# A change to a kernel

A Trainium2 kernel in raw Bass. Each change is traced through the code before it is run; then its result is given, and at the end why.

## The inputs

From the reference program:

~~~python
D_MODEL = 1024
BATCH = 1
SEQ = 512
DEPTH = 1
CHUNK = 64
Q_BLOCK = 128
MIX_WIDTH = D_MODEL
POOL_WIDTH = MIX_WIDTH // 2
POOL_WINDOWS = (2, 4, 8, 16)
POOL_GROUPS = len(POOL_WINDOWS)
POOL_GROUP_DIM = POOL_WIDTH // POOL_GROUPS
ATTN_WIDTH = MIX_WIDTH - POOL_WIDTH
DIFF_HEAD_DIM = 64
V_HEAD_DIM = 2 * DIFF_HEAD_DIM
N_DIFF_HEADS = ATTN_WIDTH // V_HEAD_DIM
IN_WIDTH = POOL_WIDTH + 3 * ATTN_WIDTH
D_FF = 2816
CONV_WIDTH = 3
ROPE_THETA = 10000.0
EPS = 1e-6
PLE_DIM = 256
ATT_HEADS = 8
ATT_HEAD_DIM = 64
KV_LATENT = 128
IDX_HEADS = 8
IDX_HEAD_DIM = 64
TOPK_MAX = 256
ATT_SCALE = ATT_HEAD_DIM ** -0.5
IDX_W_SCALE = (IDX_HEADS ** -0.5) * (IDX_HEAD_DIM ** -0.5)
REL_BUCKETS = 32
REL_MAX_DIST = 128
HG_HEADS = 4
HG_KEY_DIM = 128
HG_VAL_DIM = 128
ATT_WIDTH = ATT_HEADS * ATT_HEAD_DIM
IDX_Q_WIDTH = IDX_HEADS * IDX_HEAD_DIM
HG_KW = HG_HEADS * HG_KEY_DIM
HG_VW = HG_HEADS * HG_VAL_DIM
N_IN = sum(IN_SPLITS)
_drawn_inputs = setup_inputs
def setup_inputs(seed=0):
    out = dict(first_inputs(seed))
    for name, value in second_inputs(seed + 1).items():
        if name != "x":
            out[name + "_2"] = value
    return out
def setup_inputs(seed=0):
    import zlib
    import numpy as np
    out = dict(_drawn_inputs(seed))
    spreads = {}
    factors = {'lambda_k2': 6.949,
     'conv_b': 2.762,
     'rel_bias_2': 4.572,
     'kv_norm_g_2': 3.614,
     'kidx_norm_g_2': 3.128,
     'b_gate_2': 8.0,
     'ffn2_pre_g_2': 2.889,
     'ffn2_post_g_2': 4.305,
     'ple_pre_g_2': 18.262,
     'hgrn_lb_2': 3.087,
     'hgrn_norm_g_2': 4.877,
     'ple_post_g_2': 3.143}
    for name, (base, spread) in spreads.items():
        noise = np.random.default_rng([zlib.crc32(name.encode()), seed]).standard_normal(out[name].shape)
        drawn = base * np.exp(spread * noise) if base else spread * noise
        out[name] = __import__('jax').numpy.asarray(drawn.astype(out[name].dtype))
    for name, factor in factors.items():
        out[name] = (out[name] * factor).astype(out[name].dtype)
    return out
~~~

## The kernel

This version passes the check below. Parts that the changes do not touch are left out, as marked.

~~~python
from contextlib import ExitStack
import numpy as np
import concourse.bass as bass
from concourse import mybir
F32 = mybir.dt.float32
F32R = mybir.dt.float32r
I32 = mybir.dt.int32
ALU = mybir.AluOpType
ACT = mybir.ActivationFunctionType
AX_X = mybir.AxisListType.X
P = 128
T = 512
D = 1024
DC = D // P
FF = 2816
FC = FF // P
# ... lines 17 to 30 left out
DOWN_CHUNKS = FC // 2
SLOT = DOWN_CHUNKS * P
SLOTS = 4
# ... lines 34 to 36 left out
PARAMS = {}
_at = 0
for _name, _n in (("norm_mix_g", 8), ("norm_ffn_g", 8), ("norm_final_g", 8), ("pool_scale", 4),
# ... lines 40 to 44 left out
    PARAMS[_name] = (_at, _n)
# ... lines 46 to 53 left out
STAGES = (("proj1", 16, DC), ("wo", DC, DC), ("up1", 2 * FC, DC), ("down1", 2 * DC, DOWN_CHUNKS),
          ("up2", 2 * FC, DC), ("down2", 2 * DC, DOWN_CHUNKS), ("proj2", len(TILES2), DC),
          ("branch", 2 * DC, 4), ("out", DC, DC),
          ("up3", 2 * FC, DC), ("down3", 2 * DC, DOWN_CHUNKS), ("pproj", 2, DC), ("ple", DC, DC))
UNIT = {}
_at = 0
for _name, _n, _c in STAGES:
    UNIT[_name] = (_at, _n, _c)
# ... lines 62 to 68 stand in the diff
    for rate in rates:
        pieces, left = [], min(rate, end - at)
        while left:
            n = min(left, DC - at % DC)
            pieces.append((at // DC, at % DC, at % DC + n))
            at, left = at + n, left - n
        steps.append(pieces)
    assert at == end, (at, end)
    return steps
def closed(pieces):
    return [t for t, _, end in pieces if end == DC]
# ... lines 80 to 88 left out
TILE = {}
_uses = [0] * BANKS
def _tile(name, i, bank_):
    TILE[name, i] = (bank_, _uses[bank_])
    _uses[bank_] += 1
def _tiles(name, first, end, over=BANKS, start=0):
    for i in range(first, end):
        _tile(name, i, start + i % over)
_tiles("proj1", 0, 16, 3)
_tiles("attn", 0, HEADS, 1, 3)
_tiles("wo", 0, DC)
_tiles("up1", 0, 2 * FC)
_tiles("down1", 0, DC)
_tiles("up2", 0, 2 * FC)
_tiles("down2", 0, DC)
_tiles("proj2", 0, TILES2.index("gate0"))
_tiles("proj2", TILES2.index("gate0"), len(TILES2), 2)
_tiles("olat", 0, DSA_HEADS, 2, 2)
_tiles("hgrn", 0, HEADS, 2, 2)
_tiles("branch", 0, 2 * DC)
_tiles("out", 0, DC)
_tiles("up3", 0, 2 * FC)
_tiles("down3", 0, DC)
_tiles("pproj", 0, DC)
_tiles("ple", 0, DC)
# ... lines 114 to 170 left out
SQUARE = {n: 8 * i for i, n in enumerate(
# ... lines 172 to 214 left out
def two_blocks(nc, ins, spill, bias_rows, out):
    with ExitStack() as ctx:
# ... lines 217 to 220 left out
        def placer(start, end):
            at = [start]
            def put(name, shape, dtype=F32):
                size = (int(np.prod(shape[1:])) * 4 + 31) // 32 * 32
# ... lines 225 to 232 left out
        raw = keep("raw", [P, SLOTS, SLOT])
        w_lo = placer(raw_at, keep.at[0])("w_lo", [P, SLOTS, SLOT], F32R)
        w_hi = keep("w_hi", [P, SLOTS, SLOT], F32R)
# ... lines 236 to 240 left out
        h_hi = keep("h_hi", [P, FC, T], F32R)
        h_lo = keep("h_lo", [P, FC, T], F32R)
# ... lines 243 to 246 left out
        sum_sq = keep("sum_sq", [P, T])
        sq = keep("sq", [P, 2, T])
# ... lines 249 to 255 left out
        val = keep("val", [P, T])
# ... lines 257 to 344 left out
        def tile_bank(stage, i):
            return bank[TILE[stage, i][0]]
        def aux_bank(*name):
            return bank[BANKS + AUX[name] % AUX_BANKS]
        def tile_sem(stage, i):
            return bank_free[TILE[stage, i][0]]
        def tile_read(stage, i):
            return tile_sem(stage, i), TILE[stage, i][1] + 1
        def tile_done(stage, i):
            per_tile = 2 if stage.startswith("down") else 1
            return unit_done, UNIT[stage][0] + per_tile * (i + 1)
# ... lines 356 to 364 left out
        unit_high = sem("unit_high")
        unit_split = sem("unit_split")
        unit_done = sem("unit_done")
# ... lines 368 to 377 left out
        sq_ready = sem("sq_ready")
        sum_added = sem("sum_added")
        head_sq = sem("head_sq")
        chunk_ready = sem("chunk_ready")
# ... lines 382 to 403 left out
        high_done = sem("high_done")
        silu_ready = sem("silu_ready")
        gate_ready = sem("gate_ready")
        hidden_ready = sem("hidden_ready")
# ... lines 408 to 435 left out
        def _(sp):
            def load_unit(src, u, slot, size):
                sp.dma_start(raw[:, slot, 0:size], src).then_inc(raw_loaded[slot], 16)
            def load_stage(name):
                first, n, blocks = UNIT[name]
                src = ins["w_" + name]
                size = blocks * P
# ... lines 443 to 446 left out
                if loops:
                    with sp.Fori(0, loops) as it:
                        for j in range(SLOTS):
                            u = first + straight + j
                            sp.wait_ge(unit_done, u - SLOTS + 1 + it * SLOTS)
                            unit = src[bass.ds(it * SLOTS + (straight + j), 1), :, :]
                            load_unit(unit.rearrange("u p m -> (u p) m"), u, u % SLOTS, size)
                for i in range(straight + loops * SLOTS, n):
                    u = first + i
                    sp.wait_ge(unit_done, u - SLOTS + 1)
# ... lines 457 to 465 left out
            for name, n, _ in STAGES:
# ... lines 467 to 472 left out
        def _(pool):
            def split_unit(u, size, it=0, per_loop=0):
                slot, half = u % SLOTS, u % SLOTS
# ... lines 476 to 491 stand in the diff
                if loops > 1:
                    with pool.Fori(0, loops) as it:
                        for j in range(SLOTS):
                            split_unit(first + start + j, size, it, SLOTS)
                    start += SLOTS * loops
                for i in range(start, end):
                    split_unit(first + i, size)
            def split_for(t):
                u = UNIT["proj2"][0] + t + 3
                split_unit(u, BLOCKS_OF[u] * P)
            def make_diff(e):
# ... lines 503 to 508 left out
                src = run[:, h % 2, max(0, l - 6), :].rearrange("p (n c) -> p n c", c=2 * b)
                to = diff[:, e % 2, :].rearrange("p (n c) -> p n c", c=2 * b)
                mid = src[:, :, b - 1:b].broadcast_to([P, T // (2 * b), b])
                ins_ = pool.tensor_tensor(to[:, :, 0:b], mid, src[:, :, 0:b], ALU.subtract)
# ... lines 513 to 525 stand in the diff
            for a in range(DSA_STEPS + 4):
                if a < DSA_STEPS:
                    h, i = a // QB, a % QB
                    end, first_col = (i + 1) * P, (QB - 1 - i) * P
# ... lines 530 to 536 left out
                    pool.tensor_tensor(bias_mask[a % 2][:, 0:end], t_bias[:, h % 2, first_col:first_col + end],
                                       score[i][:, :], ALU.add).then_inc(bias_mask_ready, 1)
                if a >= 3:
                    for t in closed(FILL2[a - 3]):
                        split_for(t)
            make_diff(0)
# ... lines 543 to 555 stand in the diff
            def wait(pair):
                pe.wait_ge(pair[0], pair[1])
            def wait_bank(stage, i, turn=0):
                number, former = TILE[stage, i]
                if former:
                    pe.wait_ge(bank_free[number], former + turn)
            def unit_blocks(u, n, dst, chunk_at, hi, lo, first, last, it=0, per_loop=0, ready=None,
                            units=1):
                half = u % SLOTS
                pe.wait_ge(unit_split, u + 1 + it * per_loop)
                for c in range(n):
# ... lines 567 to 569 left out
                    wh, wl = w_hi[:, half, c * P:(c + 1) * P], w_lo[:, half, c * P:(c + 1) * P]
# ... lines 571 to 573 left out
                if units:
                    step.then_inc(unit_done, units)
            def project(stage, i, ready=None, hi=a_hi, lo=a_lo):
                first, _, blocks = UNIT[stage]
                wait_bank(stage, i)
                unit_blocks(first + i, blocks, tile_bank(stage, i), 0, hi, lo, True, True, ready=ready)
            def fill(stage, pieces):
                for t, c0, c1 in pieces:
                    u, dst = UNIT[stage][0] + t, tile_bank(stage, t)
                    if c0 == 0:
                        wait_bank(stage, t)
                        pe.wait_ge(unit_split, u + 1)
# ... lines 586 to 591 left out
                    if c1 == DC:
                        step.then_inc(unit_done, 1)
# ... lines 594 to 606 left out
            def sum_x(name):
                pe.wait_ge(sum_added, SQUARE[name] + DC)
                stat_bank_free(name)
                sum_columns(sum_sq).then_inc(total_ready, 1)
            def sum_head(group, h):
# ... lines 612 to 614 left out
                sum_columns(sq[:, h % 2, :], QB * h).then_inc(total_ready if h == HEADS - 1 else head_summed, 1)
# ... lines 616 to 657 left out
            def down(stage, turn):
# ... lines 659 to 670 left out
                wait(tile_read("proj1", t))
# ... lines 672 to 748 left out
                    first_tiles("proj2", "mixpre")
# ... lines 750 to 760 left out
                        wait(tile_read("proj2", 2))
# ... lines 762 to 773 left out
                        wait(tile_read("proj2", 7 + m // 2))
# ... lines 775 to 779 left out
                        wait(tile_read("proj2", 11 + m))
# ... lines 781 to 788 left out
                        wait(tile_read("proj2", 3 + h // 2))
# ... lines 790 to 878 left out
            for i, units in [(0, 1), (2, 0), (1, 1), (3, 2)] + [(i, 1) for i in range(4, 2 * DC)]:
                first = UNIT["branch"][0]
                wait_bank("branch", i)
                chunks = 4 * (i % 2)
                unit_blocks(first + i, 4, tile_bank("branch", i), chunks, a_hi, a_lo, True, True,
                            ready=(act_ready, SPLIT["y"] + chunks) if i < 2 else None, units=units)
# ... lines 885 to 894 left out
            for i in range(DC):
                dst, u = tile_bank("pproj", i), UNIT["pproj"][0] + i // 4
                wait_bank("pproj", i)
                pe.wait_ge(unit_split, u + 1)
# ... lines 899 to 906 left out
                step.then_inc(unit_done if i % 4 == 3 else head_ready, 1)
            total_x("post2")
            first_tiles("ple", "plepre")
# ... lines 910 to 913 left out
        def _(act):
            fn = nc.scalar.activation
            def wait(pair):
                act.wait_ge(pair[0], pair[1])
            def unit_high_part(u, it=0, per_loop=0):
                if u >= LAST_UNIT:
                    return
                slot, size = u % SLOTS, BLOCKS_OF[u] * P
                act.wait_ge(raw_loaded[slot], 16 * (u // SLOTS + 1) + it * (16 * per_loop // SLOTS))
                fn(w_hi[:, slot, 0:size], raw[:, slot, 0:size], ACT.Copy).then_inc(unit_high, 1)
            def units_done(v, it=0, per_loop=0):
                act.wait_ge(unit_done, v + it * per_loop)
                if v + 2 not in EARLY:
                    unit_high_part(v + 2, it, per_loop)
            def tile_finished(stage, i):
# ... lines 929 to 934 stand in the diff
                if q >= 2:
                    act.wait_ge(sum_added, q - 1)
                fn(sq[:, q % 2, :], src, ACT.Square).then_inc(sq_ready, 1)
# ... lines 938 to 941 left out
            def square_head(group, h, src):
                if h >= 2:
                    act.wait_ge(head_summed, h - 1 + (3 if group == "hgrn" else 0))
                fn(sq[:, h % 2, :], src[:, h, :], ACT.Square).then_inc(head_sq, 1)
            def high(c, dst):
                act.wait_ge(chunk_ready, c + 1)
                fn(dst, chunk[:, c % 2, :], ACT.Copy).then_inc(hi_ready, 1)
# ... lines 949 to 959 stand in the diff
            def highs(stage, first=0, n=DC, dst=a_hi):
                for k in range(first, first + n):
# ... lines 962 to 968 stand in the diff
                              (onehot[:, :], "c_onehot"), (rel[:, :], "rel")):
                src = ins[name].rearrange("p (g c) -> p g c", g=4) if name == "c_count" else ins[name]
                act.dma_start(dst, src).then_inc(const1_loaded, 16)
# ... lines 972 to 978 left out
            for k in range(DC):
                if k in START_UNITS:
                    unit_high_part(START_UNITS.index(k))
# ... lines 982 to 990 left out
            def keep_tile1(t):
                tile_finished("proj1", t)
# ... lines 993 to 998 left out
                fn(unrot[:, r % 2, :], tile_bank("proj1", t)[:, :], ACT.Copy).then_inc(tile_sem("proj1", t), 1)
# ... lines 1000 to 1007 left out
            for a in range(ATT_STEPS + 2):
# ... lines 1009 to 1026 left out
                if 1 <= a <= ATT_STEPS:
                    act.wait_ge(aux_ready, AUX["turn", a - 1] + 1)
                    n = ((a - 1) % QB + 1) * P
                    fn(attn_t[:, (a - 1) % 2, 0:n], aux_bank("turn", a - 1)[:, 0:n], ACT.Copy).then_inc(
                        aux_sem("turn", a - 1), 1)
# ... lines 1032 to 1043 left out
                if a >= 2 and (a - 2) % QB == QB - 1:
                    h = (a - 2) // QB
                    act.wait_ge(head_ready, h + 1)
                    fn(o1[:, h, :], tile_bank("attn", h)[:, :], ACT.Copy).then_inc(tile_sem("attn", h), 1)
                    wait(tile_read("attn", h))
                    if h == 0:
                        act.wait_ge(sum_added, DC)
                    square_head("head", h, o1)
                if a == ATT_STEPS:
                    highs("mix1", 0, 4)
            unit_high_part(UNIT["wo"][0] + 3)
# ... lines 1055 to 1061 stand in the diff
                scaled_high("norm_ffn_g", k)
            take_root("norm2", D)
            def silu_pairs(i, it=0, per_loop=0):
                first = UNIT["up1"][0]
                for j in (i, i + 1):
                    units_done(first + 2 * j + 1, it, 2 * per_loop)
                    units_done(first + 2 * j + 2, it, 2 * per_loop)
                    act.wait_ge(gate_ready, j + 1 + it * per_loop)
                    fn(silu[:, :], gate[:, :], ACT.Silu).then_inc(silu_ready, 1)
            silu_pairs(0)
            with act.Fori(0, FC // 2 - 2) as it:
# ... lines 1073 to 1079 stand in the diff
            def silus(stage, turn):
                first = UNIT[stage][0]
                slots = [gate, silu]
                def one(i, it=0, per_loop=0):
                    if i:
                        units_done(first + 2 * i + 1, it, 2 * per_loop)
                    act.wait_ge(tile_sem(stage, 2 * i), TILE[stage, 2 * i][1] + 1 + it * (2 * per_loop // BANKS))
                    fn(slots[i % 2][:, :], slots[i % 2][:, :], ACT.Silu).then_inc(silu_ready, 1)
                    if i:
                        units_done(first + 2 * i + 2, it, 2 * per_loop)
                one(0)
                one(1)
                with act.Fori(0, FC // 2 - 2) as it:
                    one(2, it, 2)
                    one(3, it, 2)
                one(FC - 2)
# ... lines 1096 to 1114 left out
            def keep_gate(n):
                s = SPILLED["gate"] + n - TILES2.index("gate0")
                tile_finished("proj2", n)
                act.wait_ge(spill_out[s % 2], 16 * (s // 2))
                fn(spill_slot[s % 2][:, :], tile_bank("proj2", n)[:, :], ACT.Copy).then_inc(tile_sem("proj2", n), 1)
                wait(tile_read("proj2", n))
                act.dma_start(spill[s], spill_slot[s % 2][:, :]).then_inc(spill_out[s % 2], 16)
            for n, name in enumerate(TILES2[:LEAD2]):
# ... lines 1123 to 1127 left out
                    tile_finished("proj2", n)
                if kind in ("ckv", "kidx"):
                    wait(tile_read("proj2", n))
                    fn(sq[:, n, :], (ckv_raw, kidx_raw)[n][:, :], ACT.Square).then_inc(head_sq, 1)
                elif kind in SPILLED:
                    s = SPILLED[kind] + t
                    wait(tile_read("proj2", n))
# ... lines 1135 to 1265 left out
            def open_gates(m):
                act.wait_ge(gates_scaled, m + 1)
                for n in range(2):
                    slot = gates_in[:, 2 * (m % 2) + n, :]
# ... lines 1270 to 1272 left out
                tile_finished("branch", 2 * m)
                tile_finished("branch", 2 * m + 1)
# ... lines 1275 to 1288 left out
            for i in range(DC):
# ... lines 1290 to 1293 left out
                fn(p_proj[:, i, :], tile_bank("pproj", i)[:, :], ACT.Copy).then_inc(tile_sem("pproj", i), 1)
# ... lines 1295 to 1297 left out
            for i in range(DC + 1):
                if i < DC:
                    if i >= 2:
                        tile_finished("ple", i)
                    wait(tile_read("ple", i))
# ... lines 1303 to 1307 left out
        def _(dve):
            v = nc.vector
            steps = [0]
            def step(ins_, it=0, per_loop=0):
                steps[0] += 1
                ins_.then_inc(dve_step, 1)
                dve.wait_ge(dve_step, steps[0] + (it * per_loop if per_loop else 0))
            def wait(pair):
                dve.wait_ge(pair[0], pair[1])
# ... lines 1317 to 1329 left out
            def norm_heads(group, src, g, before):
                invert(group, HEADS * QB)
                make_diagonal()
                for h in range(HEADS):
# ... lines 1334 to 1340 left out
                    if h:
                        dve.wait_ge(chunk_ready, c)
                    v.scalar_tensor_tensor(chunk[:, c % 2, :], src[:, h, :], g(h), rstd[:, :], ALU.mult,
                                           ALU.mult).then_inc(chunk_ready, 1)
                    made(c)
                low(before + HEADS - 1, a_lo[:, 3 + HEADS, :], a_hi[:, 3 + HEADS, :])
            def rsqrt(name):
                invert(name)
                make_diagonal()
                take_rstd(name)
            def low(c, dst, hi):
                dve.wait_ge(hi_ready, c + 1)
                v.tensor_tensor(dst, chunk[:, c % 2, :], hi.bitcast(F32), ALU.subtract).then_inc(act_ready, 1)
            def made(c):
                dve.wait_ge(chunk_ready, c + 1)
# ... lines 1356 to 1367 stand in the diff
                c0 = SPLIT[stage]
                for k in range(DC + 1):
                    if k < DC:
                        slot_free(c0 + k)
                        v.scalar_tensor_tensor(chunk[:, (c0 + k) % 2, :], x[:, k, :], prm(g, k), rstd[:, :],
                                               ALU.mult, ALU.mult).then_inc(chunk_ready, 1)
# ... lines 1374 to 1376 left out
            def add_square(stage, k):
                q = SQUARE[stage] + k
                dve.wait_ge(sq_ready, q + 1)
                if k == 0:
                    v.tensor_copy(sum_sq[:, :], sq[:, q % 2, :]).then_inc(sum_added, 1)
# ... lines 1382 to 1395 stand in the diff
                    if k < DC:
                        if last_read is not None:
                            wait(last_read(k))
# ... lines 1399 to 1401 left out
                                                    ALU.mult, ALU.mult))
                        v.tensor_tensor(x[:, k, :], x[:, k, :], chunk[:, k % 2, :], ALU.add).then_inc(signal, 1)
                    if k and square_stage:
# ... lines 1405 to 1410 stand in the diff
            v.memset(neg_row[:, 64:P], 0.0)
            step(v.memset(one_row[:, :], 1.0))
            dve.wait_ge(par_loaded, 16)
            for k in range(DC):
                scaled_low("norm1", "norm_mix_g", k)
                add_square("norm1", k)
            dve.sem_inc(chunk_ready, DC)
            for name, factor in (("attn_norm_g", 1.0 - LAM_INIT), ("ffn1_post_g", 0.5), ("ffn2_post_g", 0.5)):
                first, n = PARAMS[name]
# ... lines 1420 to 1425 left out
            step(v.tensor_scalar(turns[:, :], angle[:, :], float(1 / (2 * np.pi)), ROUND, ALU.mult, ALU.add))
# ... lines 1427 to 1431 left out
            v.tensor_scalar(cos[:, :], cos[:, :], -1.0, float(np.pi / 2), ALU.mult, ALU.add).then_inc(trig_in, 1)
            step(v.tensor_tensor(lam_in[:, 0:3:2, :], lam_in[:, 0:3:2, :], lam_in[:, 1:4:2, :], ALU.mult))
            v.tensor_reduce(small[:, 1:3], lam_in[:, 0:3:2, :], AX_X, ALU.add).then_inc(lam_sum, 1)
            lb = PARAMS["hgrn_lb0"][0]
            v.tensor_tensor(small[:, 32:36], par[:, lb:lb + 4], par[:, lb + 4:lb + 8], ALU.subtract).then_inc(
# ... lines 1437 to 1443 left out
            def take_tile1(t):
# ... lines 1445 to 1447 left out
                wait(tile_done("proj1", t))
# ... lines 1449 to 1454 left out
                v.tensor_tensor(dst, tile_bank("proj1", t)[:, :], rstd[:, :], ALU.mult).then_inc(
                    tile_sem("proj1", t), 1)
            def rotate(t):
                _, r = aux_of_tile1(t)
                raw_q = unrot[:, r % 2, :]
                dst = (q1, k1)[r % 2][:, r // 2, :]
                wait(tile_read("proj1", t))
# ... lines 1462 to 1468 left out
                v.tensor_tensor(dst, dst, rope_a[:, :], ALU.add).then_inc(rope_done, 1)
                dve.wait_ge(rope_done, r + 1)
            def pool_difference(t):
                g = TILES1[t][1]
                w = WINDOWS[g]
                wait(tile_read("proj1", t))
# ... lines 1475 to 1483 left out
                v.tensor_tensor(diff_[:, 0:w], rope_a[:, 0:w], token[:, 0:w], ALU.subtract).then_inc(pool_ready, 1)
# ... lines 1485 to 1491 left out
            for a in range(ATT_STEPS + 1):
# ... lines 1493 to 1501 left out
                if a:
# ... lines 1503 to 1506 left out
                    if b >= 2:
                        dve.wait_ge(aux_ready, AUX["turn", b - 2] + 1)
# ... lines 1509 to 1513 left out
                    v.scalar_tensor_tensor(attn[:, b % 2, 0:end], p0, small[:, 16 + s:17 + s], p1, ALU.mult,
                                           ALU.add).then_inc(attn_ready, 1)
# ... lines 1516 to 1526 left out
            for g in range(4):
# ... lines 1528 to 1530 left out
                step(v.tensor_scalar(chunk[:, c % 2, :], aux_bank("pool", g)[:, :], prm("pool_scale", g), None,
                                     ALU.mult))
                dve.sem_inc(aux_sem("pool", g), 1)
# ... lines 1534 to 1544 stand in the diff
                dve.wait_ge(bias_out[n], 16 * (DSA_HEADS // 2))
# ... lines 1546 to 1563 stand in the diff
                                                    ALU.mult, ALU.add), it, per)
                        step(v.scalar_tensor_tensor(dst[:, 2:T], b[:, 0:T - 2], tap("conv_w0", i), dst[:, 2:T],
# ... lines 1566 to 1580 stand in the diff
                if k < DC:
                    v.scalar_tensor_tensor(x[:, k, :], x[:, k, :], prm("norm_final_g", k), rstd[:, :], ALU.mult,
# ... lines 1583 to 1618 stand in the diff
            def take_tile2(n):
                name = TILES2[n]
                kind, t = name.rstrip("0123456789"), int(name[len(name.rstrip("0123456789")):] or 0)
                wait(tile_done("proj2", n))
# ... lines 1623 to 1627 left out
                elif kind == "qa":
# ... lines 1629 to 1631 left out
                elif kind == "i":
# ... lines 1633 to 1638 left out
                v.tensor_tensor(dst, tile_bank("proj2", n)[:, :], rstd_mix[:, :], ALU.mult).then_inc(
                    tile_sem("proj2", n), 1)
            def norm_keys(name):
# ... lines 1642 to 1644 left out
                wait(tile_read("proj2", n))
# ... lines 1646 to 1655 left out
            def index_step(s):
# ... lines 1657 to 1662 left out
                else:
                    v.scalar_tensor_tensor(score[i][:, :], relu[:, s % 2, 0:w], widx[:, i, h:h + 1],
                                           score[i][:, :], ALU.mult, ALU.add).then_inc(relu_used, 1)
# ... lines 1666 to 1729 left out
            def make_keys(h):
# ... lines 1731 to 1734 left out
                v.tensor_scalar(hf[:, s, :], hf[:, s, :], small[:, 40 + h:41 + h], small[:, 36 + h:37 + h],
                                ALU.mult, ALU.add).then_inc(f_ready, 1)
                dve.wait_ge(f_ready, h + 1)
                v.tensor_scalar(hk[:, s, :], hf[:, s, :], -1.0, 1.0, ALU.mult, ALU.add).then_inc(k_ready, 1)
# ... lines 1739 to 1763 left out
            def split_for(t):
                u = UNIT["proj2"][0] + t + 3
                size = BLOCKS_OF[u] * P
                dve.wait_ge(unit_high, u + 1)
                dve.wait_ge(unit_split, u)
                v.tensor_tensor(w_lo[:, u % SLOTS, 0:size], raw[:, u % SLOTS, 0:size],
                                w_hi[:, u % SLOTS, 0:size].bitcast(F32), ALU.subtract).then_inc(unit_split, 1)
# ... lines 1771 to 1789 left out
                for t in closed(pieces):
                    split_for(t)
            for t in range(4):
# ... lines 1793 to 1798 stand in the diff
                for n in range(2):
                    slot = gates_in[:, 2 * (m % 2) + n, :]
                    scaled = v.tensor_tensor(slot, slot, rstd_mix[:, :], ALU.mult)
# ... lines 1802 to 1808 left out
            for m in range(DC):
                c = SPLIT["merged"] + m
                dve.wait_ge(gates_open, 2 * m + 2)
                for n in range(2):
                    wait(tile_done("branch", 2 * m + n))
                    v.tensor_tensor(gated[:, n, :], gates_in[:, 2 * (m % 2) + n, :],
                                    tile_bank("branch", 2 * m + n)[:, :], ALU.mult).then_inc(
                        tile_sem("branch", 2 * m + n), 1)
                    wait(tile_read("branch", 2 * m + n))
                slot_free(c)
                v.tensor_tensor(chunk[:, c % 2, :], gated[:, 0, :], gated[:, 1, :], ALU.add).then_inc(
                    chunk_ready, 1)
                if m + 1 < DC:
# ... lines 1822 to 1831 stand in the diff
                n = SPLIT["p"] + c
                slot_free(n)
                v.tensor_copy(chunk[:, n % 2, :], pe_in[:, c, :]).then_inc(chunk_ready, 1)
# ... lines 1835 to 1847 stand in the diff
                    dve.wait_ge(ple_open, k)
                    wait(tile_read("pproj", k - 1))
                    v.tensor_tensor(p_proj[:, k - 1, :], p_proj[:, k - 1, :], slots[(k - 1) % 2][:, :],
                                    ALU.mult).then_inc(y_ready, 1)
                    dve.wait_ge(y_ready, k)
                if k >= 2:
                    add_square("plepost", k - 2)
            add_square("plepost", DC - 1)
# ... lines 1856 to 1866 left out
def _layout(i):
    w2 = i["w_in_2"][0]
    at = {}
# ... lines 1870 to 1872 left out
        at[name] = pos
# ... lines 1874 to 1876 left out
        first = at[name] + P * int(tile[len(name):] or 0)
# ... lines 1878 to 1882 left out
    proj1 = np.concatenate([w1[:, first1[kind] + h * P:first1[kind] + (h + 1) * P] for kind, h in TILES1], axis=1)
    up1 = i["w_up"][0]
# ... lines 1885 to 1942 left out
~~~

## The check

Each version is built for the chip and then run in the instruction-level simulator with its race detector on. The run must end, and the outputs must be finite and agree with the reference within bounds. A version can fail by a data race, a semaphore race, a deadlock, NaN or inf, wrong values, a read of memory that it has not written, or a refusal by the build. The simulator fills memory that was never written with NaN and refuses most reads of bytes that still belong to an earlier tile. The race detector takes semaphore waits and drains, with what follows from them, as order. Queue order serves between TensorE's matmuls and transposes, except in the row-tile case below; on another engine it does not order a compute instruction's write after an earlier compute instruction's read, whatever the distance. It also counts as data races, when nothing orders them, two engines on one PSUM bank and 32-partition quadrant, reads included; two matmuls from different row tiles of one tiling mode into one bank and quadrant; and two Pool instructions in which different Q7 cores both read or both write the same 16 partitions, the cores being counted from each operand's start partition. A wait on an engine's compute instruction covers its earlier compute instructions. Most reads of SBUF or PSUM bytes last written under another tensor's name are refused, padding included.

## Change 1, to the kernel above

~~~diff
--- before.py
+++ after.py
@@ -62,7 +62,6 @@
     _at += _n
 START_UNITS = [0, 2, 4]
 EARLY = {UNIT[name][0] + 3 for name in ("proj1", "wo", "up1", "up2", "proj2", "branch", "out", "up3", "ple")}
-POOL_SUMS = {"up2": "pre1", "proj2": "mixpre", "up3": "pre2", "ple": "plepre"}
 BLOCKS_OF = [c for _, n, c in STAGES for _i in range(n)]
 def spread(first_tile, end_tile, rates):
     steps, at, end = [], first_tile * DC, end_tile * DC
@@ -476,16 +475,6 @@
                 hi, lo, src = w_hi[:, half, 0:size], w_lo[:, half, 0:size], raw[:, slot, 0:size]
                 pool.wait_ge(unit_high, u + 1 + it * per_loop)
                 pool.tensor_tensor(lo, src, hi.bitcast(F32), ALU.subtract).then_inc(unit_split, 1)
-            def add_squares(stage):
-                for k in range(1, DC):
-                    q = SQUARE[stage] + k
-                    pool.wait_ge(sq_ready, q + 1)
-                    if k == 1:
-                        pool.tensor_tensor(sum_sq[:, :], sq[:, 0, :], sq[:, 1, :], ALU.add).then_inc(sum_added, 2)
-                    else:
-                        pool.wait_ge(sum_added, q)
-                        pool.tensor_tensor(sum_sq[:, :], sum_sq[:, :], sq[:, q % 2, :], ALU.add).then_inc(
-                            sum_added, 1)
             def split_units(name, start, end):
                 first, size = UNIT[name][0], UNIT[name][2] * P
                 loops = max(0, end - start) // SLOTS
@@ -513,13 +502,9 @@
                 if b <= 32:
                     ins_ = pool.tensor_tensor(to[:, :, b:2 * b], src[:, :, b:2 * b], mid, ALU.subtract)
                 ins_.then_inc(diff_ready, 1)
-            for name, n, _ in STAGES[:6]:
-                split_units(name, 0, min(n, SLOTS))
-                if name in POOL_SUMS:
-                    add_squares(POOL_SUMS[name])
-                split_units(name, SLOTS, n)
-            split_units("proj2", 0, SLOTS)
-            add_squares("mixpre")
+            split_units("proj1", 0, UNIT["proj1"][1])
+            split_units("wo", 0, SLOTS)
+            pool.wait_ge(unit_split, UNIT["proj2"][0] + SLOTS)
             split_units("proj2", SLOTS, LEAD2 + 3)
             pool.wait_ge(const2_loaded, 16 * 3)
             pool.wait_ge(rstd_ready, STAT["kidx"] + 1)
@@ -543,13 +528,6 @@
             for e in range(HGRN_STEPS):
                 if e + 1 < HGRN_STEPS:
                     make_diff(e + 1)
-            pool.wait_ge(unit_split, UNIT["branch"][0] + 3)
-            split_units("branch", 3, 2 * DC)
-            for name, n, _ in STAGES[8:]:
-                split_units(name, 0, min(n, SLOTS))
-                if name in POOL_SUMS:
-                    add_squares(POOL_SUMS[name])
-                split_units(name, SLOTS, n)
         @block.tensor
         def _(pe):
             mm = nc.tensor.matmul
@@ -929,6 +907,12 @@
                 per_tile = 2 if stage.startswith("down") else 1
                 for n in range(per_tile):
                     units_done(UNIT[stage][0] + per_tile * i + n + 1)
+            def last_tile_finished(stage):
+                v = UNIT[stage][0] + UNIT[stage][1]
+                if stage.startswith("down"):
+                    units_done(v - 1)
+                unit_high_part(v + 2)
+                act.wait_ge(unit_done, v)
             def square(stage, k, src, made):
                 q = SQUARE[stage] + k
                 wait(made)
@@ -949,11 +933,12 @@
             def scaled_high(g, k):
                 fn(a_hi[:, k, :], x[:, k, :], ACT.Copy, scale=prm(g, k)).then_inc(hi_ready, 1)
             def scaled_highs(stage, g, before, units):
-                unit_high_part(UNIT[units][0] + 3)
                 for k in range(DC):
                     act.wait_ge(x_ready, before + k + 1)
                     scaled_high(g, k)
                     square(stage, k, x[:, k, :], (x_ready, before + k + 1))
+                    if k == 3:
+                        unit_high_part(UNIT[units][0] + 3)
                 take_root(stage, D)
                 for n in range(2):
                     units_done(UNIT[units][0] + n + 1)
@@ -962,7 +947,10 @@
                     high(SPLIT[stage] + k, dst[:, k, :])
             def keep_branch(stage, square_stage):
                 for k in range(DC):
-                    tile_finished(stage, k)
+                    if k == DC - 1:
+                        last_tile_finished(stage)
+                    else:
+                        tile_finished(stage, k)
                     square(square_stage, k, tile_bank(stage, k)[:, :], tile_done(stage, k))
                     fn(y[:, k, :], tile_bank(stage, k)[:, :], ACT.Copy).then_inc(tile_sem(stage, k), 1)
             for dst, name in ((rot[:, :], "c_rot"), (pool_w[:, :, :], "pool_w"), (count[:, :, :], "c_count"),
@@ -1055,7 +1043,10 @@
             take_root("head", P, HEADS * QB)
             highs("mix1", 4, 4)
             for k in range(DC):
-                tile_finished("wo", k)
+                if k == DC - 1:
+                    last_tile_finished("wo")
+                else:
+                    tile_finished("wo", k)
                 square("norm2", k, x[:, k, :], tile_read("wo", k))
             unit_high_part(UNIT["up1"][0] + 3)
             for k in range(DC):
@@ -1073,7 +1064,10 @@
                 silu_pairs(2, it, 2)
             silu_pairs(FC - 2)
             for k in range(DC):
-                tile_finished("down1", k)
+                if k == DC - 1:
+                    last_tile_finished("down1")
+                else:
+                    tile_finished("down1", k)
                 square("final1", k, x[:, k, :], tile_read("down1", k))
             take_root("final1", D)
             scaled_highs("pre1", "ffn1_pre_g", 0, "up2")
@@ -1356,12 +1350,18 @@
             def slot_free(c):
                 if c >= 2:
                     dve.wait_ge(act_ready, c - 1)
+            def split_unit(u, it=0, per_loop=0):
+                slot, size = u % SLOTS, BLOCKS_OF[u] * P
+                dve.wait_ge(unit_high, u + 1 + it * per_loop)
+                v.tensor_tensor(w_lo[:, slot, 0:size], raw[:, slot, 0:size], w_hi[:, slot, 0:size].bitcast(F32),
+                                ALU.subtract).then_inc(unit_split, 1)
             def scaled_low(stage, g, k):
                 dve.wait_ge(hi_ready, SPLIT[stage] + k + 1)
                 v.scalar_tensor_tensor(a_lo[:, k, :], x[:, k, :], prm(g, k), a_hi[:, k, :].bitcast(F32), ALU.mult,
                                        ALU.subtract).then_inc(act_ready, 1)
-            def scaled_done(stage):
+            def scaled_done(stage, units):
                 dve.sem_inc(chunk_ready, DC)
+                split_unit(UNIT[units][0] + 3)
                 rsqrt(stage)
             def norm_to_split(name, stage, g):
                 rsqrt(name)
@@ -1382,14 +1382,29 @@
                 else:
                     dve.wait_ge(sum_added, q)
                     v.tensor_tensor(sum_sq[:, :], sum_sq[:, :], sq[:, q % 2, :], ALU.add).then_inc(sum_added, 1)
+            def splits_after(stage, k):
+                u = UNIT[stage][0]
+                if stage.startswith("down"):
+                    if k < DC - 1:
+                        split_unit(u + 2 * k + 3)
+                        split_unit(u + 2 * k + 4)
+                elif 0 < k < DC - 1:
+                    split_unit(u + k + 3)
+            def late_splits(stage, k):
+                u = UNIT[stage][0]
+                if stage.startswith("down") and k == DC - 2:
+                    split_unit(u + 2 * DC + 1)
+                    split_unit(u + 2 * DC + 2)
+                if not stage.startswith("down") and k == DC - 1:
+                    split_unit(u + DC + 2)
             def add_tiles(stage, square_stage):
-                for k in range(DC + 1):
-                    if k < DC:
-                        wait(tile_done(stage, k))
-                        v.tensor_tensor(x[:, k, :], x[:, k, :], tile_bank(stage, k)[:, :], ALU.add).then_inc(
-                            tile_sem(stage, k), 1)
-                    if k:
-                        add_square(square_stage, k - 1)
+                for k in range(DC):
+                    wait(tile_done(stage, k))
+                    v.tensor_tensor(x[:, k, :], x[:, k, :], tile_bank(stage, k)[:, :], ALU.add).then_inc(
+                        tile_sem(stage, k), 1)
+                    splits_after(stage, k)
+                    add_square(square_stage, k)
+                    late_splits(stage, k)
             def add_branch(name, g, src, last_read, signal, before, square_stage=None, split=None):
                 rsqrt(name)
                 for k in range(DC + 1):
@@ -1405,6 +1420,7 @@
                         add_square(square_stage, k - 1)
                     if k and split:
                         scaled_low(split[0], split[1], k - 1)
+                        add_square(split[0], k - 1)
             v.memset(pool_in[:, :, 0:PAD], 0.0)
             v.memset(pool_s[:, :, 0:PAD], 0.0)
             v.memset(neg_row[:, 0:64], NEG)
@@ -1534,11 +1550,11 @@
                 dve.sem_inc(chunk_ready, 1)
                 low(c, a_lo[:, g, :], a_hi[:, g, :])
             norm_heads("head", o1, lambda h: prm("attn_norm_g", h), SPLIT["mix1"] + 4)
+            dve.wait_ge(unit_split, UNIT["wo"][0] + SLOTS)
             add_tiles("wo", "norm2")
             for k in range(DC):
                 scaled_low("norm2", "norm_ffn_g", k)
-            dve.sem_inc(chunk_ready, DC)
-            rsqrt("norm2")
+            scaled_done("norm2", "up1")
             def hidden_at(buf, it, j):
                 return buf[:, bass.ds(it * 2 + j, 1), :].rearrange("p k t -> p (k t)")
             for n in range(2):
@@ -1546,18 +1562,19 @@
             first = UNIT["up1"][0]
             per = 14
             b = sq[:, 0, :]
-            at_loop = steps[0]
-            with dve.Fori(0, FC // 2) as it:
+            def conv_pairs(turn, it=0, skip=0):
                 def tap(name, tile):
-                    at = PARAMS[name][0] + tile
+                    at = PARAMS[name][0] + 4 * turn + tile
                     return par[:, bass.ds(it * 4 + at, 1)]
                 for j in range(2):
                     for n, dst in ((0, gate), (1, val)):
                         i = 2 * j + n
-                        dve.wait_ge(unit_done, first + i + 1 + it * 4)
+                        dve.wait_ge(unit_done, first + 4 * turn + i + 1 + it * 4)
                         v.tensor_tensor(b[:, :], tile_bank("up1", i)[:, :], rstd[:, :], ALU.mult).then_inc(
                             tile_sem("up1", i), 1)
-                        dve.wait_ge(tile_sem("up1", i), TILE["up1", i][1] + 1 + it)
+                        dve.wait_ge(tile_sem("up1", i), TILE["up1", i][1] + 1 + turn + it)
+                        if i >= skip:
+                            split_unit(first + 4 * turn + i + 3, it, 4)
                         step(v.tensor_scalar(dst[:, :], b[:, :], tap("conv_w2", i), tap("conv_b", i), ALU.mult,
                                              ALU.add), it, per)
                         step(v.scalar_tensor_tensor(dst[:, 1:T], b[:, 0:T - 1], tap("conv_w1", i), dst[:, 1:T],
@@ -1566,15 +1583,21 @@
                                                     ALU.mult, ALU.add), it, per)
                         if n == 0:
                             dve.sem_inc(gate_ready, 1)
-                    dve.wait_ge(silu_ready, it * 2 + (j + 1))
+                    at = 2 * turn + j
+                    dve.wait_ge(silu_ready, it * 2 + (at + 1))
                     step(v.tensor_tensor(val[:, :], silu[:, :], val[:, :], ALU.mult), it, per)
-                    v.tensor_scalar(hidden_at(h_hi, it, j), val[:, :], 1.0, None, ALU.mult).then_inc(high_done, 1)
-                    dve.wait_ge(high_done, it * 2 + (j + 1))
-                    v.tensor_tensor(hidden_at(h_lo, it, j), val[:, :], hidden_at(h_hi, it, j).bitcast(F32),
+                    v.tensor_scalar(hidden_at(h_hi, it, at), val[:, :], 1.0, None, ALU.mult).then_inc(high_done, 1)
+                    dve.wait_ge(high_done, it * 2 + (at + 1))
+                    v.tensor_tensor(hidden_at(h_lo, it, at), val[:, :], hidden_at(h_hi, it, at).bitcast(F32),
                                     ALU.subtract).then_inc(hidden_ready, 1)
-                    dve.wait_ge(hidden_ready, it * 2 + (j + 1))
+                    dve.wait_ge(hidden_ready, it * 2 + (at + 1))
+            conv_pairs(0, skip=1)
+            at_loop = steps[0]
+            with dve.Fori(0, FC // 2 - 2) as it:
+                conv_pairs(1, it)
             assert steps[0] - at_loop == per
-            steps[0] += per * (FC // 2 - 1)
+            steps[0] += per * (FC // 2 - 3)
+            conv_pairs(FC // 2 - 1)
             add_tiles("down1", "final1")
             rsqrt("final1")
             for k in range(DC + 1):
@@ -1583,36 +1606,50 @@
                                            ALU.mult).then_inc(x_ready, 1)
                 if k:
                     scaled_low("pre1", "ffn1_pre_g", k - 1)
-            scaled_done("pre1")
+                    add_square("pre1", k - 1)
+            scaled_done("pre1", "up2")
             def hiddens(stage, turn):
                 first = UNIT[stage][0]
                 slots = [gate, silu]
-                with dve.Fori(0, FC // 2) as it:
+                def pairs(at, it=0, skip=0):
+                    u0 = first + 4 * at
                     for j in range(2):
-                        (g, g_uses), (u, u_uses) = TILE[stage, 2 * j], TILE[stage, 2 * j + 1]
-                        dve.wait_ge(unit_done, first + 2 * j + 1 + it * 4)
+                        (g, g_uses), (u, u_uses) = TILE[stage, 4 * at + 2 * j], TILE[stage, 4 * at + 2 * j + 1]
+                        n = FC * turn + 2 * at + j + 1
+                        dve.wait_ge(unit_done, u0 + 2 * j + 1 + it * 4)
                         v.tensor_tensor(slots[j][:, :], bank[g][:, :], rstd[:, :], ALU.mult).then_inc(bank_free[g], 1)
-                        dve.wait_ge(unit_done, first + 2 * j + 2 + it * 4)
+                        if 2 * j >= skip:
+                            split_unit(u0 + 2 * j + 3, it, 4)
+                        dve.wait_ge(unit_done, u0 + 2 * j + 2 + it * 4)
                         v.tensor_tensor(val[:, :], bank[u][:, :], rstd[:, :], ALU.mult).then_inc(bank_free[u], 1)
                         dve.wait_ge(bank_free[u], u_uses + 1 + it)
-                        dve.wait_ge(silu_ready, FC * turn + j + 1 + it * 2)
+                        dve.wait_ge(silu_ready, n + it * 2)
                         step(v.tensor_tensor(val[:, :], slots[j][:, :], val[:, :], ALU.mult), it, 2)
-                        v.tensor_scalar(hidden_at(h_hi, it, j), val[:, :], 1.0, None, ALU.mult).then_inc(
+                        v.tensor_scalar(hidden_at(h_hi, it, 2 * at + j), val[:, :], 1.0, None, ALU.mult).then_inc(
                             high_done, 1)
-                        dve.wait_ge(high_done, FC * turn + j + 1 + it * 2)
-                        v.tensor_tensor(hidden_at(h_lo, it, j), val[:, :],
-                                        hidden_at(h_hi, it, j).bitcast(F32), ALU.subtract).then_inc(
+                        dve.wait_ge(high_done, n + it * 2)
+                        v.tensor_tensor(hidden_at(h_lo, it, 2 * at + j), val[:, :],
+                                        hidden_at(h_hi, it, 2 * at + j).bitcast(F32), ALU.subtract).then_inc(
                             hidden_ready, 1)
-                        dve.wait_ge(hidden_ready, FC * turn + j + 1 + it * 2)
-                steps[0] += 2 * (FC // 2 - 1)
+                        dve.wait_ge(hidden_ready, n + it * 2)
+                        split_unit(u0 + 2 * j + 4, it, 4)
+                pairs(0, skip=1)
+                with dve.Fori(0, FC // 2 - 2) as it:
+                    pairs(1, it)
+                steps[0] += 2 * (FC // 2 - 3)
+                pairs(FC // 2 - 1)
             def branch_kept(stage, square_stage):
                 for k in range(DC):
+                    wait(tile_done(stage, k))
+                    splits_after(stage, k)
                     add_square(square_stage, k)
+                    late_splits(stage, k)
             hiddens("up2", 1)
             branch_kept("down2", "post1")
             add_branch("post1", "ffn1_post_g", y, lambda k: tile_read("down2", k), x_ready, DC,
                        split=("mixpre", "mix_pre_g"))
             dve.sem_inc(chunk_ready, DC)
+            split_unit(UNIT["proj2"][0] + 3)
             invert("mixpre")
             make_diagonal()
             take_rstd("mixpre", rstd_mix)
@@ -1793,6 +1830,7 @@
                 dve.wait_ge(hi_ready, SPLIT["y"] + t + 1)
                 v.tensor_tensor(a_lo[:, t, :], ya[:, t, :], a_hi[:, t, :].bitcast(F32), ALU.subtract).then_inc(
                     act_ready, 1)
+            split_unit(UNIT["branch"][0] + 3)
             dve.wait_ge(hg_loaded, 16 * HEADS)
             def scale_gates(m):
                 dve.wait_ge(gates_loaded[m % 2], 32 * (m // 2 + 1))
@@ -1822,10 +1860,13 @@
                     scale_gates(m + 1)
                 made(c)
                 low(c, h_lo[:, m, :], h_hi[:, m, :])
+                for u in (2 * m + 3, 2 * m + 4) if m else (4,):
+                    split_unit(UNIT["branch"][0] + u)
+            split_unit(UNIT["out"][0] + 3)
             branch_kept("out", "postmix")
             add_branch("postmix", "mix_post_g", y, lambda k: tile_read("out", k), x_ready, 2 * DC,
                        split=("pre2", "ffn2_pre_g"))
-            scaled_done("pre2")
+            scaled_done("pre2", "up3")
             hiddens("up3", 2)
             for c in range(2):
                 dve.wait_ge(p_loaded, 32)
@@ -1835,13 +1876,17 @@
                 made(n)
                 low(n, a_hi[:, 2 + c, :], a_hi[:, c, :])
             branch_kept("down3", "post2")
+            for i in (1, 2):
+                split_unit(UNIT["ple"][0] + i)
             add_branch("post2", "ffn2_post_g", y, lambda k: tile_read("down3", k), x_ready, 3 * DC,
                        split=("plepre", "ple_pre_g"))
-            scaled_done("plepre")
+            scaled_done("plepre", "ple")
             slots = [gate, silu]
             for k in range(DC + 1):
                 if k < DC:
                     wait(tile_done("ple", k))
+                    if 0 < k < 5:
+                        split_unit(UNIT["ple"][0] + k + 3)
                     v.tensor_tensor(slots[k % 2][:, :], tile_bank("ple", k)[:, :], rstd[:, :], ALU.mult).then_inc(
                         tile_sem("ple", k), 1)
                 if k:
~~~

### Trace

1. Diff inventory.
 - POOL_SUMS and Pool's add_squares go. Pool keeps proj1, wo 0..3, a wait on unit_split, and proj2 from 4 onward. Its branch and later splits go.
 - ACT gains last_tile_finished (used for wo, down1 and keep_branch). scaled_highs moves unit_high_part(first+3) to k == 3.
 - DVE gains split_unit, splits_after and late_splits. add_tiles loses its lag. add_branch and the pre1 loop gain add_square.
 - The conv and hiddens loops are peeled into first, nine looped, and last.
 - DVE splits are added around branch, out, pproj and ple, plus a wait before add_tiles("wo").
 - Touched: w_lo, sum_sq, unit_split, unit_high, sum_added.

2. Unit numbers: proj1 0-15, wo 16-23, up1 24-67, down1 68-83, up2 84-127, down2 128-143, proj2 from 144. Is every unit split exactly once and in order?
 - Pool makes 0..19.
 - DVE on wo: k=1..6 gives 20..25, late 26, scaled_done 27.
 - conv_pairs(0, skip=1) gives 28, 29, 30. The loop gives 31..34 first, 47..50 at it=4, 63..66 at it=8. The last turn gives 67..70.
 - down1: k=0..6 gives 71..84, late 85, 86, then 87.
 - hiddens up2: 88, 89, 90, loop 91..126, last 127..130.
 - down2: 131..144, late 145, 146, then 147.
 - Pool's `wait_ge(unit_split, UNIT["proj2"][0] + SLOTS)` is 148, met exactly after unit 147.
 The first half closes by count.

3. Second half, with B the first branch unit.
 - DVE gives B+3, then 4, then 5,6 up to 17,18 at m=7, then out+3 = B+19.
 - out gives +4..+9 and +10. With up3 = out+8 those reach up3+2, then up3+3.
 - hiddens ends at up3+46 = down3+2. down3 gives +3..+16, +17, +18, and down3+18 is ple+0.
 - Then ple+1, +2, +3, and k=1..4 gives ple+4..+7. No gap, no duplicate.

4. Two engines increment unit_split; can a wait be met by the wrong one? DVE waits for wo+4 = 20, Pool's last before the handoff. Pool waits for 148. DVE's split_for waits `unit_split, u`. The last t of proj2 yields B+2. Pool's old wait for B+3 marks the same boundary, and B+3 now follows on DVE. Which engine's fill makes the final proj2 splits is in left-out lines, though DVE's printed `closed(pieces)` loop precedes the handoff.

5. last_tile_finished raises v+2 before waiting for v. Is that slot free? Unit v+2 takes the slot of v-2, so unit_done >= v-1 suffices. For down stages `units_done(v - 1)` gives it; for wo and out, tile_finished(6) waited v-1. SP loads raw for v+2 at unit_done v-1 also. unit_high order stays v+1, v+2, v+3. Unit v+3 needs v-1 finished, and the final `act.wait_ge(unit_done, v)` gives that.

6. w_lo hazards: split_unit waits only on unit_high. ACT raised it after unit_done covered u-4, so the PE read of the old w_lo is ordered before the write, and so is the raw DMA. The older split of that slot preceded the PE use. This chain spans semaphores, not queue order. Operands are SBUF from partition 0 in the same form as split_for.

7. Does DVE wait for a unit_high that ACT cannot reach?
 - wo, k: split 16+k+3 needs ACT's tile_finished(k). ACT's previous square needs tile_read(k-1) and old sums, both done.
 - conv, tile n: split n+3. For even n ACT raises it at the head of silu j, needing only silu j-1. For odd n it needs unit_done n+1, which DVE has also waited for. Both precede ACT's gate_ready wait.
 - hiddens: one(i) raises 2i+3 first and 2i+4 after the silu; DVE asks for 2i+4 after silu_ready. Unit 4 in pair 0 comes from scaled_highs' second units_done.
 - down, k=6: late needs v+1 and v+2, raised once unit_done is v-1, i.e. index 14 done. Index 14 was split at k=5, and tile 7's bank was freed at k=3.
 None blocks.

8. scaled_highs at k=3: square needs sum_added q-1, so squares through k-2. DVE performs add_square(k-1) in iteration k, after x_ready for k. ACT k=2 needs square 0, done in DVE iteration 1. ACT k=7 needs square 5, done in iteration 6. The unit+3 high then exists before DVE's scaled_done split, which precedes rsqrt, so PE tiles placed before the statistic are fed too.

9. sum_sq is overwritten by add_square(…, 0). Each prior sum was read by PE's column sum, and DVE passed rsqrt or invert on that result, as with norm2 after norm1, pre1 after final1, mixpre after post1, pre2 after postmix, plepre after post2, plepost after plepre. Pool's former +2 becomes 1+1, with the same totals. ACT's reuse of sq is held by `sum_added, q - 1`.

10. Peeled arithmetic. The conv loop has 14 steps, nine trips, correction 14*8 with FC // 2 - 3 = 8. hiddens: 2*8. Tap index 4*turn+tile: last 40+3 = 43. Hidden index 2*10+1 = 21. silu_ready reaches 22 in conv and FC*turn + 22 later. Bank waits: conv `+ 1 + turn + it`; hiddens reads TILE at the peeled index, then adds it. All match four banks. b is read after the tile_sem wait, and the inserted split writes only w_lo.

11. Branch: PE runs units 0,2,1,3, and units 0..3 are split before DVE's loop. Iteration m splits 2m+3, 2m+4 after low(c), which needs ACT's high(c). If ACT waited for units up to 2m+3 before high(m), m=1 would need unit 5, split only later, and both would stop. If ACT's tile_finished(2m), (2m+1) belong to iteration m, they need units up to 2m+1 = 3 at m=1 and 15 at m=7, all split one iteration earlier, and they raise exactly 2m+3 and 2m+4 (2m+3 is EARLY at m=0, hence the lone 4). The lines joining open_gates to this loop are left out, as is the place of ACT's B+3 high. The printed splits fit the second arrangement.

12. ple: k=2 needs high ple+5, raised at ACT i=2 before its read wait. Reaching i=2 takes y_ready from DVE k=1. k=3 and k=4 repeat with y_ready 2 and 3 already given. ple+1 and ple+2 need ACT's pproj section, partly unseen; printed PE pproj work does not wait on the post2 normalisation.

13. Pool's removed waits: its later work now follows unit 147's split, which DVE makes after the mixpre sums. Nothing printed reads a Pool result of the removed kind.

14. Weighing: no certain fault is found. The riskiest new access is split_unit's write of w_lo from DVE, closed by `dve.wait_ge(unit_high, u + 1 + it * per_loop)` and ACT's preceding unit_done wait. The remaining doubt is a deadlock in the branch loop of step 11. The forecast is a pass.

Verdict before the run: it passes the check (chance of passing: 80 in 100).

### Result

The version passed the check. It also gave the right result on a Trainium2 chip.

## Why change 1 passed

A near version failed with a semaphore race:

~~~text
SemaphoreRace: DVE (I-9177) increments semaphore 105:unit_split from 20 to 21 and is not ordered after PE (I-1898)'s wait for it >= 20, which can be met by Pool (I-787) (incremented it to 20) and also by this update: on hardware the wait may pass after either.
~~~

From that version to this one:

~~~diff
--- before.py
+++ after.py
@@ -1551,4 +1551,5 @@
                 low(c, a_lo[:, g, :], a_hi[:, g, :])
             norm_heads("head", o1, lambda h: prm("attn_norm_g", h), SPLIT["mix1"] + 4)
+            dve.wait_ge(unit_split, UNIT["wo"][0] + SLOTS)
             add_tiles("wo", "norm2")
             for k in range(DC):
~~~

The change moves more of `unit_split`'s increments from Pool to DVE. Pool makes the first 20 increments (units 0 to 19), then DVE takes over. DVE's first split in `add_tiles("wo", ...)` is at k=1: unit 20, the increment meant to make 21. Its own waits are `unit_done` 18 and `unit_high` 21, and neither says that Pool has split unit 19.

Without `dve.wait_ge(unit_split, UNIT["wo"][0] + SLOTS)` (16 + 4 = 20), DVE's increment could land while Pool stood at 19. PE's wait for `>= 20`, which guards unit 19, would then pass with that unit's `w_lo` unwritten. The near version lacks only this line. Its message names the pair: DVE's increment from 20 to 21, and PE's wait that Pool's increment or DVE's can meet.

With the line, Pool's twentieth increment precedes every DVE one, so a late PE wait is already rightly met. The message and the pass bear out the rule: an increment that a wait does not count but that could also meet it must be ordered after that wait or after the increments that the wait counts. Pool's wait for 148 guards the handoff back in the same way. Wrong weights from the near version on a chip are possible, not run; this version was right on the chip.

The trace in hindsight. Step 4 decided it: it asks whether a wait can be met by the wrong engine and gives the value, "DVE waits for wo+4 = 20, Pool's last before the handoff". It does not spell out PE's wait for unit 19, and step 14 ranks the `w_lo` write above this handoff, although the near version's fault was the handoff. The unit counts of steps 2 and 3 recount correctly, 148 included. Steps 11 and 12 rested on left-out ACT lines, and part of step 4 on left-out `proj2` fills. The pass settles the branch-loop deadlock doubt of step 11 and the `ple` doubt of step 12 for this build.

To carry over. When part of a counting semaphore's increments moves to another engine, check at each handoff that the new engine's first increment is ordered after the old engine's last one, as by a wait for its count, or after the waits that count the old engine's increments; otherwise a third engine's wait can be met by the wrong one.
